# PSUM bank ownership between the pool mixer and the last feed-forward block: history evacuation order, bank of the late statistic, order of the opening matmul chunks

A Trainium2 kernel in raw Bass, reviewed for correctness before it was run.

## The reference

~~~python
import jax, jax.numpy as jnp
from jax import lax
import numpy as np
D_MODEL = 1024
BATCH = 1
SEQ = 256
DEPTH = 2
DEC_BATCH = 8
DEC_SEQ = 4
PAST_LEN = 2048
PAGE_SIZE = 128
D_A = D_MODEL // 2
D_B = D_MODEL // 2
CONV_A_WIDTH = 31
CONV_B_WIDTH = 3
POOL_WINDOWS = (2, 4, 8, 16)
N_POOL_GROUPS = len(POOL_WINDOWS)
POOL_GROUP = D_MODEL // N_POOL_GROUPS
POOL_HIST = max(POOL_WINDOWS) - 1
D_FF = 256 * ((8 * D_MODEL // 3 + 255) // 256)
N_EVEN = (DEPTH + 1) // 2
N_ODD = DEPTH // 2
EPS = 1e-6
kernel_name = "hybrid_conv_pool_macaron_decode_step"
def rmsnorm(x, g):
    xf = x.astype(jnp.float32)
    y = xf * lax.rsqrt(jnp.mean(xf * xf, axis=-1, keepdims=True) + EPS)
    return (y * g.astype(jnp.float32)).astype(x.dtype)
def layernorm(x, g, b):
    xf = x.astype(jnp.float32)
    mu = jnp.mean(xf, axis=-1, keepdims=True)
    xc = xf - mu
    y = xc * lax.rsqrt(jnp.mean(xc * xc, axis=-1, keepdims=True) + EPS)
    return (y * g.astype(jnp.float32) + b.astype(jnp.float32)).astype(x.dtype)
def swiglu(h, w_in, w_out):
    gate, up = jnp.split(h @ w_in, 2, axis=-1)
    return (jax.nn.silu(gate) * up) @ w_out
def causal_dwconv(ext, w):
    return lax.conv_general_dilated(
        ext, w[:, None, :].astype(ext.dtype), window_strides=(1,), padding='VALID',
        dimension_numbers=('NWC', 'WIO', 'NWC'), feature_group_count=ext.shape[-1])
def conv_heads_mixer(h, hist_a, hist_b, w_in, conv_a_w, conv_a_b, ln_a_g, ln_a_b, conv_b_w, w_out):
    z = h @ w_in
    a_val, a_gate, b_gate, c_gate, v = jnp.split(z, [D_A, 2 * D_A, 2 * D_A + D_B, 2 * D_A + 2 * D_B], axis=-1)
    ua = a_val * jax.nn.sigmoid(a_gate)
    ext_a = jnp.concatenate([hist_a.astype(ua.dtype), ua], axis=1)
    ya = causal_dwconv(ext_a, conv_a_w) + conv_a_b.astype(ua.dtype)
    ya = jax.nn.silu(layernorm(ya, ln_a_g, ln_a_b))
    ub = c_gate * v
    ext_b = jnp.concatenate([hist_b.astype(ub.dtype), ub], axis=1)
    yb = b_gate * causal_dwconv(ext_b, conv_b_w)
    out = jnp.concatenate([ya, yb], axis=-1) @ w_out
    return out, ext_a[:, -(CONV_A_WIDTH - 1):], ext_b[:, -(CONV_B_WIDTH - 1):]
def pool_mixer(h, hist, pos0, pool_w, pool_b, pool_scale):
    T = h.shape[1]
    ext = jnp.concatenate([hist.astype(h.dtype), h], axis=1)
    cs = jnp.pad(jnp.cumsum(ext.astype(jnp.float32), axis=1), ((0, 0), (1, 0), (0, 0)))
    pos = (pos0 + jnp.arange(T)).astype(jnp.float32)
    means = []
    for g, w in enumerate(POOL_WINDOWS):
        sl = slice(g * POOL_GROUP, (g + 1) * POOL_GROUP)
        end = cs[:, POOL_HIST + 1:POOL_HIST + 1 + T, sl]
        start = cs[:, POOL_HIST + 1 - w:POOL_HIST + 1 - w + T, sl]
        count = jnp.minimum(pos + 1.0, float(w))[None, :, None]
        means.append((end - start) / count)
    pooled = jnp.concatenate(means, axis=-1) - h.astype(jnp.float32)
    pg = pooled.reshape(pooled.shape[0], T, N_POOL_GROUPS, POOL_GROUP)
    mixed = jnp.einsum('btgc,gcd->btgd', pg, pool_w.astype(jnp.float32)).reshape(pooled.shape)
    out = (mixed + pool_b.astype(jnp.float32)) * pool_scale.astype(jnp.float32)
    return out.astype(h.dtype), ext[:, -POOL_HIST:]
def setup_inputs(seed: int = 0) -> dict:
    key = jax.random.key(seed)
    ks = jax.random.split(key, 24)
    f32 = jnp.float32
    nrm = lambda k, shape, s: jax.random.normal(k, shape, f32) * s
    return {
        "x_prompt": nrm(ks[0], (BATCH, SEQ, D_MODEL), 1.0),
        "x_sample": nrm(ks[1], (DEC_BATCH, DEC_SEQ, D_MODEL), 1.0),
        "state_conv_a": nrm(ks[2], (N_EVEN, DEC_BATCH, CONV_A_WIDTH - 1, D_A), 0.5),
        "state_conv_b": nrm(ks[3], (N_EVEN, DEC_BATCH, CONV_B_WIDTH - 1, D_B), 0.5),
        "state_pool": nrm(ks[4], (N_ODD, DEC_BATCH, POOL_HIST, D_MODEL), 1.0),
        "norm_g": 1.0 + nrm(ks[5], (DEPTH, 3, D_MODEL), 0.02),
        "ffn_w_in": nrm(ks[6], (DEPTH, 2, D_MODEL, 2 * D_FF), D_MODEL ** -0.5),
        "ffn_w_out": nrm(ks[7], (DEPTH, 2, D_FF, D_MODEL), D_FF ** -0.5),
        "mix_w_in": nrm(ks[8], (N_EVEN, D_MODEL, 2 * D_A + 3 * D_B), D_MODEL ** -0.5),
        "conv_a_w": nrm(ks[9], (N_EVEN, CONV_A_WIDTH, D_A), CONV_A_WIDTH ** -0.5),
        "conv_a_b": nrm(ks[10], (N_EVEN, D_A), 0.02),
        "ln_a_g": 1.0 + nrm(ks[11], (N_EVEN, D_A), 0.02),
        "ln_a_b": nrm(ks[12], (N_EVEN, D_A), 0.02),
        "conv_b_w": nrm(ks[13], (N_EVEN, CONV_B_WIDTH, D_B), CONV_B_WIDTH ** -0.5),
        "mix_w_out": nrm(ks[14], (N_EVEN, D_A + D_B, D_MODEL), (D_A + D_B) ** -0.5),
        "pool_w": nrm(ks[15], (N_ODD, N_POOL_GROUPS, POOL_GROUP, POOL_GROUP), POOL_GROUP ** -0.5),
        "pool_b": nrm(ks[16], (N_ODD, D_MODEL), 0.02),
        "pool_scale": 0.5 + nrm(ks[17], (N_ODD, D_MODEL), 0.05),
        "final_norm_g": 1.0 + nrm(ks[18], (D_MODEL,), 0.02),
    }
def reference(x_prompt, x_sample, state_conv_a, state_conv_b, state_pool,
              norm_g, ffn_w_in, ffn_w_out, mix_w_in, conv_a_w, conv_a_b, ln_a_g, ln_a_b,
              conv_b_w, mix_w_out, pool_w, pool_b, pool_scale, final_norm_g):
    def run_group(x, hist_a, hist_b, hist_pool, pos0):
        new_a, new_b, new_p = [], [], []
        for l in range(DEPTH):
            x = x + 0.5 * swiglu(rmsnorm(x, norm_g[l, 0]), ffn_w_in[l, 0], ffn_w_out[l, 0])
            h = rmsnorm(x, norm_g[l, 1])
            if l % 2 == 0:
                e = l // 2
                m, ha, hb = conv_heads_mixer(h, hist_a[e], hist_b[e], mix_w_in[e], conv_a_w[e], conv_a_b[e],
                                             ln_a_g[e], ln_a_b[e], conv_b_w[e], mix_w_out[e])
                new_a.append(ha)
                new_b.append(hb)
            else:
                o = l // 2
                m, hp = pool_mixer(h, hist_pool[o], pos0, pool_w[o], pool_b[o], pool_scale[o])
                new_p.append(hp)
            x = x + m
            x = x + 0.5 * swiglu(rmsnorm(x, norm_g[l, 2]), ffn_w_in[l, 1], ffn_w_out[l, 1])
        y = rmsnorm(x, final_norm_g)
        return y, jnp.stack(new_a, axis=0), jnp.stack(new_b, axis=0), jnp.stack(new_p, axis=0)
    dt = x_prompt.dtype
    zero_a = jnp.zeros((N_EVEN, BATCH, CONV_A_WIDTH - 1, D_A), dt)
    zero_b = jnp.zeros((N_EVEN, BATCH, CONV_B_WIDTH - 1, D_B), dt)
    zero_p = jnp.zeros((N_ODD, BATCH, POOL_HIST, D_MODEL), dt)
    y_prompt, pa, pb, pp = run_group(x_prompt, zero_a, zero_b, zero_p, 0)
    y_sample, sa, sb, sp = run_group(x_sample, state_conv_a, state_conv_b, state_pool, PAST_LEN)
    return (y_prompt, y_sample, pa, pb, pp, sa, sb, sp)
_drawn_inputs = setup_inputs
def setup_inputs(seed=0):
    import zlib
    import numpy as np
    out = dict(_drawn_inputs(seed))
    spreads = {}
    factors = {'conv_a_b': 3.808, 'ln_a_g': 6.301, 'ln_a_b': 8.0, 'pool_b': 7.922, 'final_norm_g': 2.905}
    for name, (base, spread) in spreads.items():
        noise = np.random.default_rng([zlib.crc32(name.encode()), seed]).standard_normal(out[name].shape)
        drawn = base * np.exp(spread * noise) if base else spread * noise
        out[name] = __import__('jax').numpy.asarray(drawn.astype(out[name].dtype))
    for name, factor in factors.items():
        out[name] = (out[name] * factor).astype(out[name].dtype)
    return out
~~~

## The kernel before

This version failed with a data race:

~~~text
PsumBankConflict: PSUM bank conflict (core 0): DVE READ(psum) and the earlier Activation READ(psum) both use PSUM bank 0, partitions 0-31, and nothing orders them: the earlier instruction is Activation instruction #462 and engine DVE is only synchronized with Activation instructions through #460. Two engines may not access one 2048-byte PSUM bank within the same 32-partition quadrant at the same time, reads included and whether or not their bytes overlap (here partitions 0-127 on Activation and 0-127 on DVE): the bank is one single-ported RAM per partition and the hardware does not arbitrate. On trn2 the NEFF runs to completion and NRT reports TRAINIUM_NC_ERROR_TYPE_PSUM_COLLISION (NRT_EXEC_COMPLETED_WITH_ERR, code 1004), a colliding read can return corrupted data and a colliding Activation or DVE write is mostly dropped; measured for every pairing of a PE write, an Activation read or write and a DVE read or write in one block, clean across quadrants and across banks. Order the two with a semaphore wait, or put them on different banks. (neuron-cc's scheduler fences such pairs, in a pass concourse does not run; Tile serializes the accesses to each PSUM bank.)
Prior Instruction I-2099 : ACT Activation wait:S[c_full]>=1 out=[dt.float32@mix_set+1983:[[5760, 128], [19, 8], [1, 15]]] in=[dt.float32@psum_set+288:[[4096, 128], [1, 120]], 0, dt.float32@par_sb_set+212:[[220, 128], [1, 1]], 0] func=ActivationFunctionType.Copy  update:S[c_hist_ready]++1
[cut]
~~~

Parts that the change does not touch are left out, as marked.

~~~python
from contextlib import ExitStack
import concourse.bass as bass
from concourse import mybir
F32 = mybir.dt.float32
F32R = mybir.dt.float32r
ALU = mybir.AluOpType
ACT = mybir.ActivationFunctionType
P = 128
PROMPT, SEQS, STEP = 256, 8, 4
T = PROMPT + SEQS * STEP
D = 1024
KD = D // P
DFF = 2816
KF = DFF // P
DA = 512
KA = DA // P
TAPS_A, TAPS_B = 31, 3
HA, HB, HC = TAPS_A - 1, TAPS_B - 1, 15
WINDOWS = (2, 4, 8, 16)
EPS = 1e-6
RING, SLOT = 4, 2048
UNITS = KF // 2
IN_CHUNKS = 2 * UNITS
QUARTERS = 4
Q_SPLIT = ((0, 6), (6, 12), (12, 18), (18, 22))
OUT_CHUNKS = QUARTERS * len(Q_SPLIT)
FFN_CHUNKS = IN_CHUNKS + OUT_CHUNKS
A_UNITS = 10
A_CHUNKS = A_UNITS + 4
FFN_BASE = (0, FFN_CHUNKS + A_CHUNKS, 2 * FFN_CHUNKS + A_CHUNKS, 3 * FFN_CHUNKS + A_CHUNKS + 1)
A_BASE = FFN_CHUNKS
C_BASE = 3 * FFN_CHUNKS + A_CHUNKS
CHUNKS = C_BASE + 1 + FFN_CHUNKS
SPLIT_NORMS = (0, 1, 2, 3, 4, 5)
DIRECT_NORMS = (0, 5)
FFN_NORM = (0, 2, 3, 5)
NEXT_NORM = (1, 3, 4, 6)
FIRST_IN = 3 * (((0, 0), (1, 0), (0, 1), (1, 1)),) + (((0, 0), (0, 1), (1, 0), (1, 1)),)
SUM_STEPS = KD - 1
STAT_BANK, R_BANK = 4, 2
A_OUT_BANK = (3, 0, 1, 2, 4, 5, 6, 7)
C_BANK = (0, 1, 2, 3, 5, 6, 7, 4)
LN_BANK = (4, 5, 7, 4)
PC_G, PC_WA, PC_BA, PC_LG, PC_LB, PC_WB, PC_PB, PC_PS = 0, 56, 180, 184, 188, 192, 204, 212
PARAMS = 220
def sum_bank(n):
    return 3 if n > 0 else 5
def out_bank(m):
    return 4 + m % 4
def build(nc, a):
    ctx = ExitStack()
    with ctx:
        def sb(name, shape, dt=F32):
            return ctx.enter_context(nc.sbuf_tensor(name, shape, dt))
        def sem(name):
            return ctx.enter_context(nc.semaphore(name))
        w_raw = sb("w_raw", [P, RING, SLOT])
        w_hi = sb("w_hi", [P, RING, SLOT], F32R)
        w_lo = sb("w_lo", [P, RING, SLOT], F32R)
        x = sb("x", [P, KD, T])
        x_hi = sb("x_hi", [P, KD, T], F32R)
        x_lo = sb("x_lo", [P, KD, T], F32R)
        h_hi = sb("h_hi", [P, KF, T], F32R)
        h_lo = sb("h_lo", [P, KF, T], F32R)
        gate_buf = sb("gate_buf", [P, 4, T])
        scaled, acted = gate_buf[:, 0:2, :], gate_buf[:, 2:4, :]
        norm_buf = sb("norm_buf", [P, 4, T])
        squares, rms, square_sum = norm_buf[:, 0:2, :], norm_buf[:, 2, :], norm_buf[:, 3, :]
        r = sb("r", [P, T])
        ones = sb("ones", [P, P])
        ident = sb("ident", [P, P])
        taps_hi = sb("taps_hi", [P, TAPS_A], F32R)
        taps_lo = sb("taps_lo", [P, TAPS_A])
        eps = sb("eps", [P, 1])
        primed = sb("primed", [P, 1])
        par = sb("par_sb", [P, PARAMS])
        bias_scaled = sb("bias_scaled", [P, KD])
        count_i = sb("count_i", [P, HC], mybir.dt.int32)
        inv_count = sb("inv_count", [P, len(WINDOWS), HC])
        head = sb("head", [P, 2, HC])
        mix = sb("mix", [P, 5760])
        psum = ctx.enter_context(nc.psum_tensor("psum", [P, 8, 512], F32))
# ... lines 83 to 101 left out
        def of_mix(tiles, n):
            taken[0] += tiles * n
            return mix[:, taken[0] - tiles * n:taken[0]].rearrange("p (i n) -> p i n", i=tiles)
        state_c = of_mix(KD, SEQS * (HC + STEP)).rearrange("p i (s n) -> p (i s) n", s=SEQS)
        prompt_tail = of_mix(KD, HC)
        xg_tail = of_mix(KD, n_tail)
        y_out = mix[:, taken[0]:taken[0] + KD * T].rearrange("p (i n) -> p i n", i=KD)
        ext_c = of_mix(KD, ec_w)
        c_squares = of_mix(2, T)
        win = [buf[:, :, :].rearrange("p a b -> p (a b)")[:, 0:2 * ec_w].rearrange("p (i n) -> p i n", i=2)
               for buf in (gate_buf, norm_buf)]
        def prompt_of(ext, i, hist, at, n=PROMPT):
            return ext[:, i, at:at + n]
        def sample_of(ext, i, hist, at, n=STEP):
            s = ext[:, i, hist + PROMPT:hist + PROMPT + SEQS * (hist + STEP)]
            return s.rearrange("p (s n) -> p s n", s=SEQS)[:, :, at:at + n]
        def bank(b, lo=0, hi=T):
            return psum[:, b, lo:hi]
        def square_total(n):
            return square_sum if n == 5 else bank(sum_bank(n))
        def squares_of(n):
            return c_squares if n == 5 else squares
        def sample_cols(ap):
            return ap.rearrange("p (s n) -> p s n", s=SEQS)
        late_stat = psum[:, STAT_BANK:STAT_BANK + 2, T:T + T // 2]
        def pcol(c):
            return par[:, c:c + 1]
        w_landed = [sem(f"w_landed{i}") for i in range(RING)]
        w_high = sem("w_high")
        w_low = sem("w_low")
        w_used = sem("w_used")
        w_first = sem("w_first")
        first_high = sem("first_high")
        first_low = sem("first_low")
        x_landed = [sem(f"x_landed{i}") for i in range(2)]
        par_landed = sem("par_landed")
        hist_ab_landed = sem("hist_ab_landed")
        hist_c_landed = sem("hist_c_landed")
        consts_set = sem("consts_set")
        pads_set = sem("pads_set")
        count_set = sem("count_set")
        x_new = sem("x_new")
        xg_ready = sem("xg_ready")
        x_high = sem("x_high")
        x_low = sem("x_low")
        squared = sem("squared")
        sum_step = sem("sum_step")
        stat_full = sem("stat_full")
        rms_ready = sem("rms_ready")
        r_ready = sem("r_ready")
        pair_full = sem("pair_full")
# ... lines 153 to 185 left out
        a_state_out = sem("a_state_out")
        c_full = sem("c_full")
        c_hist_ready = sem("c_hist_ready")
        c_evacuated = sem("c_evacuated")
        tail_ready = sem("tail_ready")
# ... lines 191 to 201 left out
        def _(sp):
            def slot_free(c, more=0):
                sp.wait_ge(w_low, c - RING + 1 + more)
                if c == C_BASE + RING:
                    sp.wait_ge(w_used, C_BASE + 1)
            def load(c, dst0, src0, dst1, src1):
                sp.dma_start(dst0, src0).then_inc(w_landed[c % RING], 16)
                sp.dma_start(dst1, src1).then_inc(w_landed[c % RING], 16)
            def load_in(f, c, half, unit):
                w = a["ffn_w_in"][f // 2, f % 2].rearrange("(k p) (g n) -> p k g n", p=P, g=2)
                dst = w_raw[:, c % RING, :].rearrange("p (k g n) -> p k g n", k=4, g=2)
# ... lines 213 to 215 left out
            def first_loads():
                w = a["ffn_w_in"][0, 0].rearrange("(k p) (g n) -> p k g n", p=P, g=2)
                dst = w_raw[:, 0, :].rearrange("p (k g n) -> p k g n", k=4, g=2)
                for half, landed in ((0, w_first), (1, w_landed[0])):
                    k = slice(2 * half, 2 * half + 2)
                    for g in range(2):
                        sp.dma_start(dst[:, k, g, :], w[:, k, g, 0:2 * P]).then_inc(landed, 16)
                    tiles = slice(4 * half, 4 * half + 4)
                    sp.dma_start(x[:, tiles, :], a["x_t"][:, tiles, :]).then_inc(x_landed[half], 16)
            def load_out(f, c, part, quarter):
                w = a["ffn_w_out"][f // 2, f % 2].rearrange("(k p) n -> p k n", p=P)
# ... lines 227 to 311 left out
        def _(pool):
            pool.memset(ones[:, :], 1.0)
            pool.memset(eps[:, :], EPS).then_inc(consts_set, 1)
            pool.memset(ext_a[:, :, 0:HA], 0.0)
            pool.memset(ext_b[:, :, 0:HB], 0.0).then_inc(pads_set, 1)
            pool.iota(count_i[:, :], pattern=[[1, HC]], base=1, channel_multiplier=0).then_inc(count_set, 1)
            def low(c, n, more=0):
                pool.wait_ge(w_high, c + 1 + more)
                s = c % RING
                pool.tensor_tensor(w_lo[:, s, 0:n], w_raw[:, s, 0:n], w_hi[:, s, 0:n].bitcast(F32),
# ... lines 322 to 389 left out
            ffn(2)
            low(C_BASE, SLOT)
            ffn(3)
        def chunk_cols(c):
            for base in FFN_BASE:
                if base + IN_CHUNKS <= c < base + FFN_CHUNKS:
                    k0, k1 = Q_SPLIT[(c - base - IN_CHUNKS) % 4]
                    return (k1 - k0) * 2 * P
            return SLOT
        @block.scalar
        def _(act):
            def high(c, i=None):
                if c >= CHUNKS:
                    return
                more = 0 if i is None else i
                n = chunk_cols(c)
                act.wait_ge(w_landed[c % RING], 32 * (c // RING + 1) + 32 * more)
                if c >= RING:
                    act.wait_ge(w_used, c - RING + 1 + RING * more)
                act.activation(w_hi[:, c % RING, 0:n], w_raw[:, c % RING, 0:n], ACT.Copy).then_inc(w_high, 1)
            def norm_tile(n, m):
# ... lines 411 to 414 left out
                if n in DIRECT_NORMS:
                    act.activation(x_hi[:, m, :], x[:, m, :], ACT.Copy,
                                   scale=pcol(PC_G + KD * n + m)).then_inc(x_high, 1)
                elif n in SPLIT_NORMS:
                    act.wait_ge(xg_ready, KD * (n - 1) + m + 1)
                    b = A_OUT_BANK[m] if n == 2 else out_bank(m)
                    act.activation(x_hi[:, m, :], bank(b), ACT.Copy).then_inc(x_high, 1)
                if m == 0 and n == 2:
                    act.wait_ge(x_low, x_low_count(n, 1))
                if n == 4:
                    act.activation(xg_tail[:, m, :], x[:, m, PROMPT - HC:T], ACT.Copy,
                                   scale=pcol(PC_G + KD * n + m)).then_inc(tail_ready, 1)
                if m >= 3:
                    act.wait_ge(sum_step, SUM_STEPS * n + m - 2)
                dst = square_total(n) if m == 0 else squares_of(n)[:, m % 2, :]
                act.activation(dst, x[:, m, :], ACT.Square).then_inc(squared, 1)
            primes = [0]
            def prime(func):
                if primes[0]:
                    act.wait_ge(prime_done, primes[0])
                primes[0] += 1
                act.activation(primed[:, :], eps[:, :], func).then_inc(prime_done, 1)
            def root(n):
                act.wait_ge(stat_full, n + 1)
                dst, src = rms, bank(STAT_BANK)
                if n == 5:
                    dst, src = rms.rearrange("p (z n) -> p z n", z=2), late_stat
                act.activation(dst, src, ACT.Sqrt, bias=eps[:, :], scale=1.0 / D).then_inc(rms_ready, 1)
            def hidden(f, b, z, j, pairs_before):
                act.wait_ge(gate_scaled, pairs_before + 1)
                act.activation(acted[:, z, :], scaled[:, z, :], ACT.Silu).then_inc(gate_acted, 1)
                act.wait_ge(hid_ready, pairs_before + 1)
                act.activation(h_hi[:, j, :], bank(b), ACT.Copy).then_inc(hid_high, 1)
            def hidden_at(f, p, i=None):
                b = 4 * (p // 2 % 2) + 2 * (p % 2)
                if i is None:
                    hidden(f, b, p % 2, p, KF * f + p)
                else:
                    hidden(f, b, p % 2, bass.ds(4 * i + p, 1), 4 * i + (KF * f + p))
            def ffn(f):
                base = FFN_BASE[f]
                root(FFN_NORM[f])
                prime(ACT.Silu)
                high(base + RING)
                high(base + RING + 1)
                hidden_at(f, 0)
                hidden_at(f, 1)
                for p in range(2, 4):
                    high(base + RING + p)
                    hidden_at(f, p)
                with act.Fori(0, 3) as i:
                    for p in range(4, 8):
# ... lines 467 to 471 left out
                base += IN_CHUNKS
                prime(ACT.Sqrt)
                for q in range(QUARTERS):
                    for j in range(3):
# ... lines 476 to 483 left out
            def mixer_a():
# ... lines 485 to 487 left out
                for v in range(A_UNITS):
# ... lines 489 to 507 left out
                    for k in range(DIAGS_AT_ONCE * v, min(DIAGS_AT_ONCE * (v + 1), TAPS_A)):
                        act.activation(diag_hi[:, k, :], ident[:, :], ACT.Copy, scale=taps_hi[:, k:k + 1].bitcast(F32))
                        act.activation(diag_lo[:, k, :], ident[:, :], ACT.Copy,
                                       scale=taps_lo[:, k:k + 1]).then_inc(diag_ready, 1)
                act.wait_ge(conv_pe_full, 1)
                act.activation(y_a[:, PE_TILE, 0:PROMPT], bank(4 + PE_TILE, 0, PROMPT), ACT.Identity,
                               bias=pcol(PC_BA + PE_TILE)).then_inc(conv_pe_ready, 1)
                prime(ACT.Sqrt)
                for i in range(KA):
                    act.wait_ge(ln_centred, i + 1)
                    act.activation(ln_sq[:, i, :], y_a[:, i, :], ACT.Square).then_inc(ln_squared, 1)
                act.wait_ge(ln_var_full, 1)
                act.activation(rms, bank(5), ACT.Sqrt, bias=eps[:, :], scale=1.0 / DA).then_inc(ln_std_ready, 1)
                prime(ACT.Silu)
                for i in range(KA):
# ... lines 523 to 525 left out
                    act.activation(bank(LN_BANK[i]), y_a[:, i, :], ACT.Silu, bias=pcol(PC_LB + i),
                                   scale=pcol(PC_LG + i)).then_inc(y_ready, 1)
                    act.wait_ge(y_ready, KA + i + 1)
                    split_y(i, LN_BANK[i])
                prime(ACT.Sqrt)
                high(A_BASE + A_UNITS + RING)
                high(A_BASE + A_UNITS + 1 + RING)
# ... lines 533 to 539 left out
            def mixer_c():
                for m in range(KD):
                    if m < 6:
                        act.wait_ge(c_full, m // 2 + 1)
                    else:
                        act.wait_ge(w_used, C_BASE + 1)
                    act.activation(sample_of(ext_c, m, HC, 0, HC),
                                   bank(C_BANK[m], T, T + n_hist).rearrange("p (s n) -> p s n", s=SEQS),
                                   ACT.Copy, scale=pcol(PC_PS + m)).then_inc(c_hist_ready, 1)
                high(C_BASE + RING)
                for m in range(KD):
                    norm_tile(5, m)
            act.dma_start(par[:, :], a["par"]).then_inc(par_landed, 16)
            act.wait_ge(consts_set, 1)
            prime(ACT.Sqrt)
            def first(c, k):
                act.wait_ge(w_first if (c, k) in ((0, 0), (0, 1)) else w_landed[c], 32)
# ... lines 557 to 563 left out
                if m % 2 == 1:
                    first(0, 2 + m // 2)
            for m in range(4, KD):
                norm_tile(0, m)
            for k in range(4):
                first(1, k)
            high(2)
            high(3)
            act.activation(taps_hi[:, :], par[:, PE_COLS:PE_COLS + TAPS_A], ACT.Copy).then_inc(taps_high, 1)
            ffn(0)
            mixer_a()
            ffn(1)
            ffn(2)
            mixer_c()
            ffn(3)
        @block.tensor
        def _(pe):
            def product(b, s, col, hi, lo, k, first, last):
                w_h, w_l = w_hi[:, s, col:col + P], w_lo[:, s, col:col + P]
                pe.matmul(bank(b), w_h, hi[:, k, :], start=first, stop=False)
                pe.matmul(bank(b), w_h, lo[:, k, :], start=False, stop=False)
                return pe.matmul(bank(b), w_l, hi[:, k, :], start=False, stop=last)
            def stat(n):
                pe.wait_ge(sum_step, SUM_STEPS * (n + 1))
                if n == 5:
                    for z in range(2):
                        mm = pe.matmul(late_stat[:, z, :], ones[:, :], square_sum[:, z * T // 2:(z + 1) * T // 2],
                                       start=True, stop=True)
                    mm.then_inc(stat_full, 1)
                    return
                pe.matmul(bank(STAT_BANK), ones[:, :], square_sum, start=True, stop=True).then_inc(stat_full, 1)
            def unit_half(c, banks, half, more=0, before_last=None):
                pe.wait_ge(w_low, c + 1 + more)
                for z in range(4):
                    g, pair = z % 2, z // 2
                    if z == 3 and before_last is not None:
                        before_last()
                    for k in range(4):
                        mm = product(banks + z, c % RING, (2 * k + g) * 2 * P + pair * P, x_hi, x_lo, 4 * half + k,
                                     half == 0 and k == 0, half == 1 and k == 3)
                    if half == 1 and z == 1:
                        mm.then_inc(pair_full, 1)
                mm.then_inc(w_used, 1)
            def first(c):
                for k in range(4):
                    if k < 3:
                        pe.wait_ge(first_low, 3 * c + k + 1)
                    else:
                        pe.wait_ge(w_low, c + 1)
                    pe.wait_ge(x_low, 4 * c + k + 1)
                    for z in range(4):
                        mm = product(z, c, (2 * k + z % 2) * 2 * P + z // 2 * P, x_hi, x_lo, 4 * c + k,
                                     c == 0 and k == 0, c == 1 and k == 3)
                        if c == 1 and k == 3 and z == 1:
                            mm.then_inc(pair_full, 1)
                mm.then_inc(w_used, 1)
            def ffn(f):
                base, n = FFN_BASE[f], FFN_NORM[f]
                if f == 0:
                    first(0)
                    stat(n)
                    first(1)
                elif f == 3:
                    pe.wait_ge(x_low, x_low_count(n, 4))
                    unit_half(base, 0, 0)
                    pe.wait_ge(c_evacuated, KD)
                    unit_half(base + 1, 4, 0)
                    pe.wait_ge(x_low, x_low_count(n, KD))
                    unit_half(base + 2, 0, 1, before_last=lambda: stat(n))
                    unit_half(base + 3, 4, 1)
                else:
                    pe.wait_ge(x_low, x_low_count(n, 4))
                    unit_half(base, 0, 0, before_last=lambda: pe.wait_ge(sum_step, SUM_STEPS * (n + 1)))
                    pe.wait_ge(x_low, x_low_count(n, KD))
                    stat(n)
                    unit_half(base + 1, 0, 1)
                if f < 3:
                    pe.wait_ge(r_ready, n + 1)
                    unit_half(base + 2, 4, 0)
                    unit_half(base + 3, 4, 1)
                with pe.Fori(0, UNITS // 2 - 1) as i:
                    for j in range(4, 8):
                        if j % 2 == 0:
                            pe.wait_ge(hid_low, 4 * i + (KF * f + j - 2))
                        unit_half(base + j, 4 * (j // 2 % 2), j % 2, 4 * i)
                pe.wait_ge(hid_low, KF * f + 2 * (UNITS - 2))
                unit_half(base + IN_CHUNKS - 2, 0, 0)
                unit_half(base + IN_CHUNKS - 1, 0, 1)
                base += IN_CHUNKS
                pe.wait_ge(hid_low, KF * f + 2 * (UNITS - 1))
                nn = NEXT_NORM[f]
                with pe.Fori(0, QUARTERS // 2) as i:
                    for q in range(2):
# ... lines 657 to 660 left out
                        for part, (k0, k1) in enumerate(Q_SPLIT):
# ... lines 662 to 665 left out
                            for z in range(2):
                                for k in range(k0, k1):
                                    mm = product(4 + 2 * q + z, c % RING, (k - k0) * 2 * P + z * P, h_hi, h_lo, k,
                                                 k == 0, k == KF - 1)
                            mm.then_inc(w_used, 1)
            def mixer_a():
                for v in range(A_UNITS):
                    c = A_BASE + v
                    banks = 2 * (v % 2)
                    if v == 1:
                        stat(1)
                    if v >= 2:
                        pe.wait_ge(a_evacuated, v - 1)
                    pe.wait_ge(w_low, c + 1)
                    for k in range(KD):
                        if v == 0:
                            pe.wait_ge(x_low, x_low_count(1, k + 1))
                        for z in range(2):
                            mm = product(banks + z, c % RING, (2 * k + z) * P, x_hi, x_lo, k, k == 0, k == KD - 1)
                    mm.then_inc(w_used, 1)
                base = A_BASE + A_UNITS
                def late_part(c):
                    for k in range(KA):
                        pe.wait_ge(y_low, KA + k + 1)
                        for m in range(KA):
                            mm = product(A_OUT_BANK[m], c % RING, k * 512 + m * P, h_hi, h_lo, k, False, k == KA - 1)
                            if k == KA - 1:
                                mm.then_inc(a_out_full if m < KA - 1 else w_used, 1)
                def part(c, tiles, k_base, first, whole=True):
                    for m in tiles:
                        for k in range(KA):
                            mm = product(A_OUT_BANK[m], c % RING, k * 512 + m % 4 * P, h_hi, h_lo, k_base + k,
                                         first and k == 0, not first and k == KA - 1)
                        if not first and m % 4 < 3:
                            mm.then_inc(a_out_full, 1)
                    if whole:
                        mm.then_inc(w_used, 1)
                pe.wait_ge(diag_ready, TAPS_A)
                pe.wait_ge(row_low, 1)
                b = 4 + PE_TILE
                for k in range(TAPS_A):
# ... lines 707 to 709 left out
                    mm = pe.matmul(out, diag_lo[:, k, :], row_hi[:, k:k + PROMPT], start=False, stop=k == TAPS_A - 1)
                mm.then_inc(conv_pe_full, 1)
                for i in range(KA):
                    if i == PE_TILE:
# ... lines 714 to 717 left out
                    mm = pe.matmul(bank(4), ones[:, :], y_a[:, i, :], start=i == 0, stop=i == KA - 1)
                mm.then_inc(ln_sum_full, 1)
                pe.wait_ge(y_low, KA)
                pe.wait_ge(w_low, base + 1)
                part(base, (0, 1), KA, True, whole=False)
                for i in range(KA):
                    pe.wait_ge(ln_squared, i + 1)
                    mm = pe.matmul(bank(5), ones[:, :], ln_sq[:, i, :], start=i == 0, stop=i == KA - 1)
                mm.then_inc(ln_var_full, 1)
                part(base, (2, 3), KA, True)
                pe.wait_ge(w_low, base + 2)
# ... lines 729 to 733 left out
            def mixer_c():
                pe.wait_ge(w_low, C_BASE + 1)
                pe.wait_ge(hist_c_landed, 16)
                for g in range(4):
                    if g == 1:
                        stat(4)
                    if g == 3:
                        pe.wait_ge(rms_ready, 5)
                    pe.wait_ge(x_low, x_low_count(4, (2, 4, 8, 8)[g]))
                    for z in range(2):
# ... lines 744 to 747 left out
                        for k in range(2):
                            i, col = 2 * g + k, (2 * g + k) * 2 * P + z * P
                            mm = pe.matmul(bank(b, T, T + n_hist), w_raw[:, s, col:col + P],
                                           state_c[:, SEQS * i:SEQS * (i + 1), 0:HC], start=k == 0, stop=k == 1)
                    mm.then_inc(c_full if g < 3 else w_used, 1)
            ffn(0)
            mixer_a()
# ... lines 755 to 760 left out
        def _(dve):
# ... lines 762 to 767 left out
            def xg(n, m):
                b = A_OUT_BANK[m] if n == 2 else out_bank(m)
                dve.wait_ge(x_new, x_new_count(n, m + 1))
                dve.tensor_scalar(bank(b), x[:, m, :], pcol(PC_G + KD * n + m), None, ALU.mult).then_inc(xg_ready, 1)
            def close_tile(n, m):
                low_part(n, m)
# ... lines 774 to 784 left out
            def add_squares(n, m):
                if m > 0:
# ... lines 787 to 789 left out
                    dst = square_sum if m == KD - 1 else square_total(n)
                    dve.tensor_tensor(dst, square_total(n), squares_of(n)[:, m % 2, :], ALU.add).then_inc(sum_step, 1)
            def inverse(n, dst):
                dve.wait_ge(rms_ready, n + 1)
                dve.reciprocal(dst, rms).then_inc(r_ready, 1)
                dve.wait_ge(r_ready, n + 1)
            def hidden(f, p, i=0):
# ... lines 797 to 800 left out
                else:
                    dve.wait_ge(w_used, 4 * i + (FFN_BASE[f] + p + 1))
                dve.tensor_tensor(scaled[:, z, :], bank(b), r[:, :], ALU.mult).then_inc(gate_scaled, 1)
                dve.tensor_tensor(bank(b + 1), bank(b + 1), r[:, :], ALU.mult).then_inc(up_scaled, 1)
# ... lines 805 to 809 left out
            def ffn(f):
# ... lines 811 to 813 left out
                if f == 3:
                    dve.wait_ge(w_used, FFN_BASE[f] + 3)
                with dve.Fori(0, UNITS // 2) as i:
                    for p in range(4):
# ... lines 818 to 821 left out
                for q in range(QUARTERS):
                    dve.wait_ge(w_used, FFN_BASE[f] + IN_CHUNKS + 4 * (q + 1))
                    for m in (2 * q, 2 * q + 1):
                        dve.scalar_tensor_tensor(out=x[:, m, :], in0=bank(out_bank(m)), scalar=0.5, in1=x[:, m, :],
# ... lines 826 to 830 left out
            def glu(v):
                b = 2 * (v % 2)
                dve.wait_ge(w_used, A_BASE + v + 1)
                dve.tensor_tensor(scaled[:, v % 2, :], bank(b + 1), r[:, :], ALU.mult).then_inc(a_gate_scaled, 1)
                mark(dve.tensor_tensor(bank(b), bank(b), r[:, :], ALU.mult))
# ... lines 836 to 841 left out
            def tap_a(i, k):
# ... lines 843 to 846 left out
                if k == 0:
                    dve.tensor_scalar(acc, src, w, pcol(PC_BA + i), ALU.mult, ALU.add).then_inc(conv_prompt, 1)
                elif k == 1:
                    dve.tensor_scalar(acc, src, w, None, ALU.mult).then_inc(conv_prompt, 1)
                else:
                    dve.wait_ge(conv_prompt, n - 1)
# ... lines 853 to 857 left out
            def sum_taps(i):
# ... lines 859 to 861 left out
                dve.wait_ge(conv_sample_sum, i + 1)
                dve.tensor_scalar(res, res, pcol(PC_BA + i), None, ALU.add).then_inc(conv_sample, 1)
            def conv_b(v):
                i, b = v - KA, 2 * (v % 2)
                dve.wait_ge(w_used, A_BASE + v + 1)
                mark(dve.tensor_tensor(scaled[:, v % 2, :], bank(b), r[:, :], ALU.mult))
                mark(dve.tensor_tensor(bank(b + 1), bank(b + 1), r[:, :], ALU.mult))
# ... lines 869 to 889 left out
            def gate_b(v):
                dve.wait_ge(a_evacuated, 2 * KA)
                dve.wait_ge(w_used, A_BASE + v + 1)
                for t in range(2):
                    b, i = 2 * (v % 2) + t, 2 * (v - 2 * KA) + t
# ... lines 895 to 902 left out
            def mixer_a():
# ... lines 904 to 927 left out
                dve.wait_ge(ln_std_ready, 1)
                mark(dve.reciprocal(bank(6), rms))
                settle()
                for i in range(KA):
# ... lines 932 to 936 left out
                def add_out(m):
                    if m % 4 == 3:
                        dve.wait_ge(w_used, A_BASE + A_UNITS + m // 4 * 2 + 2)
                    else:
                        dve.wait_ge(a_out_full, 3 * (m // 4) + m % 4 + 1)
                    dve.tensor_tensor(x[:, m, :], bank(A_OUT_BANK[m]), x[:, m, :], ALU.add).then_inc(x_new, 1)
                    xg(2, m)
                for m in range(KD):
                    add_out(m)
                    if m > 0:
                        close_tile(2, m - 1)
                close_tile(2, KD - 1)
            def mixer_c():
                mark(dve.memset(ext_c[:, :, 0:HC], 0.0))
                dve.wait_ge(count_set, 1)
                mark(dve.tensor_copy(inv_count[:, 0, :], count_i[:, :]))
                settle()
                for g in (3, 2, 1, 0):
                    mark(dve.tensor_scalar(inv_count[:, g, :], inv_count[:, 0, :], float(WINDOWS[g]), None, ALU.min))
                settle()
                mark(dve.reciprocal(inv_count[:, :, :], inv_count[:, :, :]))
                mark(dve.tensor_tensor(bias_scaled[:, :], par[:, PC_PB:PC_PB + KD], par[:, PC_PS:PC_PS + KD], ALU.mult))
                inverse(4, r[:, :])
                settle()
                def scaled_out(m):
                    b, ps = C_BANK[m], pcol(PC_PS + m)
                    if m % 2 == 0:
                        if m < 6:
                            dve.wait_ge(c_full, m // 2 + 1)
                        else:
                            dve.wait_ge(w_used, C_BASE + 1)
                    mark(dve.scalar_tensor_tensor(out=prompt_of(ext_c, m, HC, HC), in0=bank(b, 0, PROMPT), scalar=ps,
                                                  in1=r[:, 0:PROMPT], op0=ALU.mult, op1=ALU.mult))
                    dve.scalar_tensor_tensor(out=sample_of(ext_c, m, HC, HC), in0=sample_cols(bank(b, PROMPT, T)),
                                             scalar=ps, in1=sample_cols(r[:, PROMPT:T]), op0=ALU.mult,
                                             op1=ALU.mult).then_inc(c_evacuated, 1)
                def less_own(m):
                    bias = bias_scaled[:, m:m + 1]
                    mark(dve.scalar_tensor_tensor(out=x[:, m, 0:PROMPT], in0=x[:, m, 0:PROMPT], scalar=bias,
                                                  in1=prompt_of(ext_c, m, HC, HC), op0=ALU.add, op1=ALU.subtract))
                    mark(dve.scalar_tensor_tensor(out=sample_cols(x[:, m, PROMPT:T]), in0=sample_cols(x[:, m, PROMPT:T]),
                                                  scalar=bias, in1=sample_of(ext_c, m, HC, HC), op0=ALU.add,
                                                  op1=ALU.subtract))
                for g, w in enumerate(WINDOWS):
                    tiles = (2 * g, 2 * g + 1)
                    for m in tiles:
                        scaled_out(m)
                    if g > 0:
                        for m in tiles:
                            close_tile(5, m - 2)
                    dve.wait_ge(c_evacuated, 2 * g + 2)
                    dve.wait_ge(c_hist_ready, 2 * g + 2)
                    settle()
                    src, tile, n, z = ext_c, slice(2 * g, 2 * g + 2), 1, 0
                    while n < w:
                        first = 2 * n - 1
                        mark(dve.tensor_tensor(win[z][:, :, first:ec_w], src[:, tile, first:ec_w],
                                               src[:, tile, first - n:ec_w - n], ALU.add))
                        if n == 1:
                            for m in tiles:
                                less_own(m)
                        settle()
                        src, tile, n, z = win[z], slice(0, 2), 2 * n, 1 - z
                    for t in range(2):
                        mark(dve.tensor_tensor(head[:, t, :], src[:, t, HC:2 * HC], inv_count[:, g, :], ALU.mult))
                    for t, m in enumerate(tiles):
                        mark(dve.scalar_tensor_tensor(out=x[:, m, HC:PROMPT], in0=src[:, t, 2 * HC:HC + PROMPT],
                                                      scalar=1.0 / w, in1=x[:, m, HC:PROMPT],
                                                      op0=ALU.mult, op1=ALU.add))
                        mark(dve.scalar_tensor_tensor(out=sample_cols(x[:, m, PROMPT:T]), in0=sample_of(src, t, HC, HC),
                                                      scalar=1.0 / w, in1=sample_cols(x[:, m, PROMPT:T]),
                                                      op0=ALU.mult, op1=ALU.add))
                        if t == 0:
                            head_set = steps[0] - 2
                        dve.wait_ge(own, head_set)
                        dve.tensor_tensor(x[:, m, 0:HC], head[:, t, :], x[:, m, 0:HC], ALU.add).then_inc(x_new, 1)
# ... lines 1013 to 1016 left out
            def final():
                inverse(6, bank(R_BANK))
                for m in range(KD):
                    dve.scalar_tensor_tensor(out=y_out[:, m, :], in0=x[:, m, :], scalar=pcol(PC_G + KD * 6 + m),
                                             in1=bank(R_BANK), op0=ALU.mult, op1=ALU.mult).then_inc(y_done, 1)
            dve.wait_ge(par_landed, 16)
            for m in range(KD):
# ... lines 1024 to 1031 left out
TAPS_BETWEEN = (10, 6, 8)
PE_TILE = KA - 1
PE_COLS = PC_WA + TAPS_A * PE_TILE
DIAGS_AT_ONCE = 5
CONV_STEPS = TAPS_A + 1
SUM_AT = (4, 6, 8)
ROW_AT = 9
PRODUCTS_AT = (6, 8, 10, 12)
INPUTS = {
# ... lines 1041 to 1044 left out
OUTPUTS = {
# ... lines 1046 to 1049 left out
def kernel(**inputs):
# ... lines 1051 to 1077 left out
    aps = {k: nc.dram_tensor(k, s, F32, kind="ExternalInput").ap() for k, s in INPUTS.items()}
    aps |= {k: nc.dram_tensor(k, s, F32, kind="ExternalOutput").ap() for k, s in OUTPUTS.items()}
# ... lines 1080 to 1091 left out
~~~

## The change

The change keeps any two engines off one PSUM bank at the same time around `mixer_c` and the start of `ffn(3)`. The Vector engine now evacuates a mixer tile only after the Scalar engine has read that tile's history columns. The sum of squares for norm 5 gets bank 7 to itself instead of spare columns of banks 4 and 5. The tensor engine therefore holds back the fourth column block of chunk `base + 1` until the Scalar engine has read the statistic, and then credits two chunks at once.

~~~diff
--- before.py
+++ after.py
@@ -36,16 +36,18 @@
 FFN_NORM = (0, 2, 3, 5)
 NEXT_NORM = (1, 3, 4, 6)
 FIRST_IN = 3 * (((0, 0), (1, 0), (0, 1), (1, 1)),) + (((0, 0), (0, 1), (1, 0), (1, 1)),)
 SUM_STEPS = KD - 1
-STAT_BANK, R_BANK = 4, 2
+R_BANK = 2
 A_OUT_BANK = (3, 0, 1, 2, 4, 5, 6, 7)
 C_BANK = (0, 1, 2, 3, 5, 6, 7, 4)
 LN_BANK = (4, 5, 7, 4)
 PC_G, PC_WA, PC_BA, PC_LG, PC_LB, PC_WB, PC_PB, PC_PS = 0, 56, 180, 184, 188, 192, 204, 212
 PARAMS = 220
 def sum_bank(n):
     return 3 if n > 0 else 5
+def stat_bank(n):
+    return 4 if n != 5 else 7
 def out_bank(m):
     return 4 + m % 4
 def build(nc, a):
     ctx = ExitStack()
@@ -122,9 +124,8 @@
         def squares_of(n):
             return c_squares if n == 5 else squares
         def sample_cols(ap):
             return ap.rearrange("p (s n) -> p s n", s=SEQS)
-        late_stat = psum[:, STAT_BANK:STAT_BANK + 2, T:T + T // 2]
         def pcol(c):
             return par[:, c:c + 1]
         w_landed = [sem(f"w_landed{i}") for i in range(RING)]
         w_high = sem("w_high")
@@ -435,12 +436,10 @@
                 primes[0] += 1
                 act.activation(primed[:, :], eps[:, :], func).then_inc(prime_done, 1)
             def root(n):
                 act.wait_ge(stat_full, n + 1)
-                dst, src = rms, bank(STAT_BANK)
-                if n == 5:
-                    dst, src = rms.rearrange("p (z n) -> p z n", z=2), late_stat
-                act.activation(dst, src, ACT.Sqrt, bias=eps[:, :], scale=1.0 / D).then_inc(rms_ready, 1)
+                act.activation(rms, bank(stat_bank(n)), ACT.Sqrt, bias=eps[:, :],
+                               scale=1.0 / D).then_inc(rms_ready, 1)
             def hidden(f, b, z, j, pairs_before):
                 act.wait_ge(gate_scaled, pairs_before + 1)
                 act.activation(acted[:, z, :], scaled[:, z, :], ACT.Silu).then_inc(gate_acted, 1)
                 act.wait_ge(hid_ready, pairs_before + 1)
@@ -584,27 +583,23 @@
                 pe.matmul(bank(b), w_h, lo[:, k, :], start=False, stop=False)
                 return pe.matmul(bank(b), w_l, hi[:, k, :], start=False, stop=last)
             def stat(n):
                 pe.wait_ge(sum_step, SUM_STEPS * (n + 1))
-                if n == 5:
-                    for z in range(2):
-                        mm = pe.matmul(late_stat[:, z, :], ones[:, :], square_sum[:, z * T // 2:(z + 1) * T // 2],
-                                       start=True, stop=True)
-                    mm.then_inc(stat_full, 1)
-                    return
-                pe.matmul(bank(STAT_BANK), ones[:, :], square_sum, start=True, stop=True).then_inc(stat_full, 1)
-            def unit_half(c, banks, half, more=0, before_last=None):
+                pe.matmul(bank(stat_bank(n)), ones[:, :], square_sum, start=True, stop=True).then_inc(stat_full, 1)
+            def unit_half(c, banks, half, more=0, before_last=None, of=range(4)):
                 pe.wait_ge(w_low, c + 1 + more)
-                for z in range(4):
+                for z in of:
                     g, pair = z % 2, z // 2
                     if z == 3 and before_last is not None:
                         before_last()
                     for k in range(4):
                         mm = product(banks + z, c % RING, (2 * k + g) * 2 * P + pair * P, x_hi, x_lo, 4 * half + k,
                                      half == 0 and k == 0, half == 1 and k == 3)
                     if half == 1 and z == 1:
                         mm.then_inc(pair_full, 1)
-                mm.then_inc(w_used, 1)
+                if len(of) == 4:
+                    mm.then_inc(w_used, 1)
+                return mm
             def first(c):
                 for k in range(4):
                     if k < 3:
                         pe.wait_ge(first_low, 3 * c + k + 1)
@@ -626,11 +621,15 @@
                 elif f == 3:
                     pe.wait_ge(x_low, x_low_count(n, 4))
                     unit_half(base, 0, 0)
                     pe.wait_ge(c_evacuated, KD)
-                    unit_half(base + 1, 4, 0)
+                    unit_half(base + 1, 4, 0, of=range(3))
                     pe.wait_ge(x_low, x_low_count(n, KD))
-                    unit_half(base + 2, 0, 1, before_last=lambda: stat(n))
+                    unit_half(base + 2, 0, 1, of=range(3))
+                    stat(n)
+                    unit_half(base + 2, 0, 1, of=range(3, 4))
+                    pe.wait_ge(rms_ready, n + 1)
+                    unit_half(base + 1, 4, 0, of=range(3, 4)).then_inc(w_used, 2)
                     unit_half(base + 3, 4, 1)
                 else:
                     pe.wait_ge(x_low, x_low_count(n, 4))
                     unit_half(base, 0, 0, before_last=lambda: pe.wait_ge(sum_step, SUM_STEPS * (n + 1)))
@@ -959,13 +958,9 @@
                 inverse(4, r[:, :])
                 settle()
                 def scaled_out(m):
                     b, ps = C_BANK[m], pcol(PC_PS + m)
-                    if m % 2 == 0:
-                        if m < 6:
-                            dve.wait_ge(c_full, m // 2 + 1)
-                        else:
-                            dve.wait_ge(w_used, C_BASE + 1)
+                    dve.wait_ge(c_hist_ready, m + 1)
                     mark(dve.scalar_tensor_tensor(out=prompt_of(ext_c, m, HC, HC), in0=bank(b, 0, PROMPT), scalar=ps,
                                                   in1=r[:, 0:PROMPT], op0=ALU.mult, op1=ALU.mult))
                     dve.scalar_tensor_tensor(out=sample_of(ext_c, m, HC, HC), in0=sample_cols(bank(b, PROMPT, T)),
                                              scalar=ps, in1=sample_cols(r[:, PROMPT:T]), op0=ALU.mult,
@@ -984,9 +979,8 @@
                     if g > 0:
                         for m in tiles:
                             close_tile(5, m - 2)
                     dve.wait_ge(c_evacuated, 2 * g + 2)
-                    dve.wait_ge(c_hist_ready, 2 * g + 2)
                     settle()
                     src, tile, n, z = ext_c, slice(2 * g, 2 * g + 2), 1, 0
                     while n < w:
                         first = 2 * n - 1
~~~

## The check

The check is the build for the chip, then a run in the instruction-level simulator with its race detector on. The run must end, and the outputs must be finite and agree with the reference within bounds. The ways it can end:

A. it passes
B. a data race: two accesses to the same memory (SBUF, PSUM or DRAM) that nothing orders, a PSUM bank conflict among them
C. a semaphore race: a wait that different increments can meet, or an increment or clear that is not ordered with a wait and can change what the wait sees
D. deadlock or hang: instructions wait on each other for ever, whether the build finds the cycle, the simulator stops, or the run times out
E. NaN or inf turns up in an output or on the way
F. wrong values: finite, but they differ from the reference by more than the check allows
G. a read of memory that was never written or still holds another tile's data, or an access out of bounds
H. the build refuses the kernel: no space, an operand or instruction that the hardware rules do not allow, or a check of the builder such as low-precision accumulation
I. the chip stops the program with an error

## The review, before the run

**History read against evacuation (the reported conflict).** The Scalar engine reads `bank(C_BANK[m], T, T + n_hist)` for m = 0..7 in order, and each read increments `c_hist_ready`. `scaled_out(m)` now opens with `dve.wait_ge(c_hist_ready, m + 1)`, so both Vector reads of that bank follow the Scalar read. The PE writes are covered transitively, because that Scalar read waited for `c_full` at `m // 2 + 1` or for `w_used` at `C_BASE + 1`. The deleted wait for `2 * g + 2` equals the wait inside `scaled_out(2g + 1)`. No cycle arises, because the eight history reads depend only on PE work that does not wait for `mixer_c` on the Vector engine.

**Banks 0-3 at the start of `ffn(3)`.** `unit_half(base, 0, 0)` runs before the `c_evacuated` wait. It does wait for `x_low_count(n, 4)`. Tile 3 of norm 5 is closed in group g = 2, after `scaled_out(0..5)`, so banks 0-3 are already drained.

**Bank 7.**
- Its last mixer users are the Scalar history read and `scaled_out(6)`. Both are ordered before `pe.wait_ge(c_evacuated, KD)`.
- `unit_half(base + 1, 4, 0, of=range(3))` touches banks 4, 5 and 6 only.
- `stat(5)` writes bank 7, and `root(5)` reads it while the PE works on bank 3.
- `pe.wait_ge(rms_ready, n + 1)` waits for 6. Roots 0..5 give exactly six increments, since the layer norm uses `ln_std_ready`.
- Only then does z = 3 of `base + 1` write bank 7.

**Written bits.** The Trainium skill's PSUM page says a starting matmul clears the bits of the whole bank in the quadrants it writes. The old `late_stat` in banks 4 and 5 would have cleared those of an open group. Now bank 7 has no open group when the statistic runs. Its product group starts afterwards with `half == 0 and k == 0`, and `base + 3` accumulates onto it. Bank 3 is still accumulated correctly by the split `base + 2`.

**Counts.**
- `w_used` goes to `base + 1` after the first chunk, then jumps to `base + 3`, then reaches `base + 4`.
- The partial calls skip the increment through `len(of) == 4`. When the 2 arrives, both `base + 1` and `base + 2` are finished.
- `high(base + 5)` waits for `base + 2`, so the `base + 1` weights survive their second reading.
- The Vector wait for `FFN_BASE[f] + 3` still means banks 0-3 are complete.
- `pair_full` is raised once by `base + 2` (z = 1, in the `range(3)` call) and once by `base + 3`. The single-z calls raise nothing.

**Deadlock.** The PE waits for `root(5)`, which needs `stat_full` = 6, already issued by the PE. Before `root(5)` the Scalar engine runs `high(C_BASE + RING)`, which needs `w_used` = `C_BASE + 1`, and the norm-5 tiles. Neither needs the held-back work. `high(base + 5)` comes after `root(5)` in program order.

**SBUF reuse.** `square_sum` occupies columns 864-1151 of `norm_buf`, beyond the 846 columns of `win[1]`. `rms` overlaps `win[1]`, but `root(5)` follows the last `sum_step`, which follows the last window read. `x_hi` and `x_lo` are not rewritten for norm 6, so reading them later for the held-back z = 3 is safe.

**Least trust.** `.then_inc(w_used, 2)` on a matmul is the only visible compute increment other than 1. The skill's overview page lists compute semaphores as stepping by 1, so a builder limit is conceivable. The tool's `++1` suggests the step is a value field, and all increments of `w_used` come from one in-order engine. Another small risk is a leftover use of `STAT_BANK` or `late_stat` in the elided lines. The code after the earlier stop also has no result yet, but it mostly reuses paths that already ran in blocks 0-2.

Chances: A 75%, B 8%, C 2%, D 3%, E 1%, F 4%, G 1%, H 5%, I 1%.

Forecast: A

## The result

The version passed the check.

## Why

The earlier run decides the first place. It stopped when a Vector read met an earlier Scalar read of `psum_set+288` in bank 0, scaled by `par_sb_set+212`. The Scalar read is the history read for m = 0: `C_BANK[0]` is 0, the history starts at column T = 288, and `PC_PS` is 212. For this bank both engines had waited only for the PE, through `c_full`, so they could read one bank together even though their columns differ.

`scaled_out` now opens with `dve.wait_ge(c_hist_ready, m + 1)`. The Scalar loop raises `c_hist_ready` once per tile in order, so count m + 1 means that the read of `C_BANK[m]` is done. That read had itself waited for the PE, so the removed PE waits are covered. A wait for m would leave the same pair unordered. No cycle forms, because the Scalar engine issues all eight history reads before `high(C_BASE + RING)` and the norm-5 tiles.

The second place is bank 7. Three orders hold it:
- `pe.wait_ge(c_evacuated, KD)` stands before any write of `ffn(3)` to banks 4-7, so the mixer's readers are finished.
- `unit_half(base + 1, 4, 0, of=range(3))` leaves bank 7 without an open group when `stat(n)` writes it.
- `pe.wait_ge(rms_ready, n + 1)` waits for 6, the increment of `root(5)`, before the PE starts z = 3 of `base + 1` there.

Two slips would have broken it (not run). With all four columns issued before the statistic, on a chip its starting matmul would replace the z = 3 partial sum, and `base + 3` would add its half onto the statistic: wrong values. Without the `rms_ready` wait, a PE write could meet the Scalar read of bank 7.

The old layout had trouble in the same region. `late_stat` lay in banks 4 and 5 while groups begun by `base + 1` were open there. By the zero-region rule cited in the review, the statistic's starting matmuls clear the written bits of the whole bank, so `base + 3` would overwrite the first half-sums in banks 4 and 5. The earlier version's run stopped at the bank 0 conflict, so this effect was not run.

The third place is `w_used`. Chunk `base` brings it to `base + 1`. The partial calls raise nothing, since `if len(of) == 4:` guards the increment. The held-back column ends with `.then_inc(w_used, 2)`, giving `base + 3`, and chunk `base + 3` gives `base + 4`.

`high(base + RING + 1)` needs `base + 2`, so the weights of `base + 1` stay until their second reading ends. If the split `base + 2` had raised the count by itself, that wait could have passed while z = 3 of `base + 1` still needed the slot. If the last call raised it by only 1, all later counts would be one short, and waits for the final count could hang. Neither was run.

`pair_full` keeps its count. Among the four opening chunks of `ffn(3)`, only the `range(3)` call of `base + 2` and the full `base + 3` reach z = 1 with `half == 1`.

The pass does not show that each wait is needed. It also does not settle the left-out lines by reading, though the build and run covered them. The build did accept an increment of 2 on a matmul.

## On a chip

The Trainium skill's page "Trainium Kernel Development and Optimization" lists compute semaphores as stepping by 1, and nothing shown runs the matmul's `.then_inc(w_used, 2)` on a chip. The pass therefore covers that step only for the build and the simulator.

## The review in hindsight

The forecast was right. Two steps decided it. One was matching `c_hist_ready` at `m + 1` to the in-order Scalar loop. The other was following bank 7 through its owners: the mixer's readers, then `stat(5)`, then `root(5)`, then the held-back z = 3 column. The `w_used` arithmetic closed the remaining doubt, because it showed that the jump by 2 arrives only after both chunks are finished.

The review gave its least trust to the increment of 2, and the build and run accepted it.

The removal of `late_stat` was examined for the written bits and for leftover uses of the name, not for its reader. The old code had a second weakness: nothing shown keeps `base + 3` from writing banks 4 and 5 while `root(5)` still reads them. The new `rms_ready` wait in the `f == 3` branch closes the matching gap on bank 7, and the review does name that wait. The omission concerns the version before and did not affect the forecast.

## What to carry to other kernels

When two engines read different columns of one PSUM bank in the same 32-partition quadrant, a shared wait on the producer does not order the two reads; check, bank by bank, that one reader waits for the other, or put their data in different banks. When a statistic borrows a bank during an open accumulation, check that no group is open there, and that the next write to the bank waits for the statistic's reader. When matmul chunks are split or reordered, recount the release semaphore so that no count frees a slot whose weights will be read again.
